# A change to a kernel

A Trainium2 kernel in Tile. Each change is traced through the code before it is run; then its result is given, and at the end why.

## The inputs

From the reference program:

~~~python
D_MODEL = 2048
BATCH = 1
SEQ = 256
DEPTH = 1
HEAD_DIM = 64
ATTN_WIDTH = D_MODEL // 2
N_Q_HEADS = ATTN_WIDTH // HEAD_DIM
N_KV_HEADS = N_Q_HEADS // 4
GQA_GROUP = N_Q_HEADS // N_KV_HEADS
N_BRANCH = 3
CMP_LEN = 32
CMP_STRIDE = 16
CMP_OVERLAP = CMP_LEN // CMP_STRIDE
SLC_LEN = 64
SLC_TOPK = 16
WINDOW = 512
Q_BLOCK = 64
CONV_CHANNELS = D_MODEL - ATTN_WIDTH
CONV_TAPS = 31
D_MIX = ATTN_WIDTH + CONV_CHANNELS
D_FF = ((8 * D_MODEL // 3 + 255) // 256) * 256
FFN_CONV_TAPS = 3
N_BUCKETS = 32
MAX_DISTANCE = 128
NORM_EPS = 1e-6
NEG_INF = -1e30
Q_COLS = ATTN_WIDTH
KV_COLS = N_BRANCH * 2 * N_KV_HEADS * HEAD_DIM
GATE_COLS = N_BRANCH * N_Q_HEADS
CONV_IN_COLS = 2 * CONV_CHANNELS
IN_COLS = Q_COLS + KV_COLS + GATE_COLS + CONV_IN_COLS
CHUNK = 64
Q_BLOCK_2 = 128
EPS = 1e-6
NEG_INF_2 = -1e30
MLA_HEADS = 16
MLA_Q_RANK = 768
MLA_KV_RANK = 512
MLA_NOPE = 128
MLA_ROPE = 64
MLA_V = 128
MLA_QK = MLA_NOPE + MLA_ROPE
ROPE_THETA = 10000.0
DIFF_HEADS = 8
def setup_inputs(seed=0):
    out = dict(first_inputs(seed))
    for name, value in second_inputs(seed + 1).items():
        if name != "x":
            out[name + "_2"] = value
    return out
def setup_inputs(seed=0):
    import zlib
    import numpy as np
    out = dict(_drawn_inputs(seed))
    spreads = {}
    factors = {'mix_norm_g': 3.949,
     'conv_b': 4.287,
     'conv_ln_g': 4.081,
     'conv_ln_b': 8.0,
     'ffn_norm_g': 3.248,
     'ffn_conv_b': 6.289,
     'attn_norm_g_2': 3.416,
     'b_gate_2': 21.687,
     'q_norm_g_2': 8.0,
     'kv_norm_g_2': 8.0,
     'lambda_k2_2': 4.734,
     'diff_norm_g_2': 24.047,
     'ffn_norm_g_2': 11.922,
     'final_norm_g_2': 21.855}
    for name, (base, spread) in spreads.items():
        noise = np.random.default_rng([zlib.crc32(name.encode()), seed]).standard_normal(out[name].shape)
        drawn = base * np.exp(spread * noise) if base else spread * noise
        out[name] = __import__('jax').numpy.asarray(drawn.astype(out[name].dtype))
    for name, factor in factors.items():
        out[name] = (out[name] * factor).astype(out[name].dtype)
    return out
~~~

## The kernel

This version passes the check below. Parts that the changes do not touch are left out, as marked.

~~~python
import math
from collections import deque
import numpy as np
import concourse.bass as bass
import concourse.tile as tile
from concourse import mybir
from concourse.masks import make_identity
F32 = mybir.dt.float32
F32R = mybir.dt.float32r
AF = mybir.ActivationFunctionType
ALU = mybir.AluOpType
AX = mybir.AxisListType
PSUM = bass.MemoryType.PSUM
DRAM = bass.MemoryType.DRAM
P = 128
T = 256
D = 2048
KT = D // P
DFF = 5632
FT = DFF // P
NG = 4
EPS = 1e-6
BIG = 3.0e38
NU = 65
AHEAD = 3
NRAW = 4
# ... lines 27 to 54 left out
class Pipe:
    def __init__(self):
        self.q = deque()
        self.later = []
    def push(self, *stages):
        self.q.append(stages)
    def busy(self):
        return bool(self.q) or any(self.later)
    def step(self):
        now = self.later.pop(0) if self.later else []
        if self.q:
# ... lines 66 to 68 left out
            for k, f in enumerate(unit[1:]):
                while len(self.later) <= k:
                    self.later.append([])
                if f:
                    self.later[k].append(f)
        for f in now:
            f()
    def drain(self):
        while self.busy():
            self.step()
class Acts:
    def __init__(self, pipe):
        self.d = {}
        self.pipe = pipe if callable(pipe) else lambda kt: pipe
    def get(self, kt):
        while kt not in self.d:
            assert self.pipe(kt).busy()
            self.pipe(kt).step()
        return self.d[kt]
    def put(self, kt, hi, lo):
        self.d[kt] = (hi, lo)
def body(tc, A, out, stop=None, dbg=None):
    nc = tc.nc
    pools = []
    def pool(**kw):
        cm = tc.tile_pool(**kw)
        p_ = cm.__enter__()
        pools.append(cm)
        return p_
    keep = pool(name="keep", bufs=1)
    big = pool(name="big", bufs=1)
    strm = pool(name="strm", bufs=4)
    sml = pool(name="sml", bufs=32)
    psA = pool(name="psA", bufs=4, space=PSUM)
    psB = pool(name="psB", bufs=3, space=PSUM)
    psO = pool(name="psO", bufs=1, space=PSUM)
    dram = pool(name="dram", bufs=1, space=DRAM)
    act, dve, pe, pool_e = nc.scalar, nc.vector, nc.tensor, nc.gpsimd
    cnt = [0]
    def nm(s):
        cnt[0] += 1
        return f"{s}{cnt[0]}"
    def U(s="u", dt=F32):
        return big.tile([P, 512], dt, name=nm(s), tag="U", bufs=NU)
    def two(t):
        return t.rearrange("p (a b) -> p a b", a=2)
    def small(s="s"):
        return sml.tile([P, 16], F32, name=nm(s), tag="sm")
    def bank(s="bg"):
        return psB.tile([P, 512], F32, name=nm(s), tag="bg")
    def mm(o, l, r, start=False, stop=False):
        pe.matmul(o, l, r, start=start, stop=stop, skip_group_check=True)
    items = []
    class Item:
        __slots__ = ("loads", "n", "mm", "post", "before", "raw", "hi", "lo", "pre")
    def add(loads, n, mmf, post=None, before=None, pre=None):
        it = Item()
        it.loads, it.n, it.mm, it.post, it.before, it.pre = loads, n, mmf, post, before, pre
        items.append(it)
    def wsrc(w, k0, nk, c0, n):
        return w[k0 * P:(k0 + nk) * P, c0:c0 + n].rearrange("(k p) c -> p k c", p=P)
    def whole(src, nk, n):
        return [(lambda raw: raw[:, :nk * n].rearrange("p (k c) -> p k c", k=nk), src)]
    def xst(acc, x, hi, lo, n, first, last):
        xh, xl = x
        for t in range(2):
            o = acc[t][:, :n]
            l1, l2 = xh[:, t * P:(t + 1) * P], xl[:, t * P:(t + 1) * P]
            mm(o, l1, hi, start=first)
            mm(o, l1, lo)
            mm(o, l2, hi, stop=last)
    def group(w, c0, n, kts, X, post, nk=2, before=None):
        st = {}
        nch = len(kts) // nk
        def mk(j):
            def f(hi, lo):
                if j == 0:
                    st["acc"] = [psA.tile([P, 512], F32, name=nm("acc"), tag="acc")
                                 for _ in range(2)]
                h3 = hi[:, :nk * n].rearrange("p (k c) -> p k c", k=nk)
                l3 = lo[:, :nk * n].rearrange("p (k c) -> p k c", k=nk)
                for kk in range(nk):
                    xst(st["acc"], X.get(kts[j * nk + kk]), h3[:, kk], l3[:, kk], n,
                        j == 0 and kk == 0, j == nch - 1 and kk == nk - 1)
            return f
        for j in range(nch):
            ld = whole(wsrc(w, kts[j * nk], nk, c0, n), nk, n)
            add(ld, nk * n, mk(j), post=(lambda: post(st["acc"])) if j == nch - 1 else None,
                before=before if j == 0 else None)
    pipes = []
    def pump():
        for p_, rate in list(pipes):
            r = rate() if callable(rate) else rate
            for _ in range(r):
                if p_.busy():
                    p_.step()
    state = {"loaded": 0, "split": 0}
    def load_upto(m):
        while state["loaded"] < min(m, len(items)):
            it = items[state["loaded"]]
            if it.pre:
                it.pre()
            it.raw = strm.tile([P, 1024], F32, name=nm("raw"), tag="raw", bufs=NRAW)
            for dst, src in it.loads:
                nc.sync.dma_start(dst(it.raw), src)
            state["loaded"] += 1
    def split_upto(m):
        while state["split"] < min(m, len(items)):
            it = items[state["split"]]
            load_upto(state["split"] + 1)
            it.hi = strm.tile([P, 1024], F32R, name=nm("hi"), tag="hi", bufs=AHEAD + 1)
            it.lo = strm.tile([P, 1024], F32R, name=nm("lo"), tag="lo", bufs=AHEAD + 1)
            n = it.n
            act.copy(it.hi[:, :n], it.raw[:, :n])
            dve.tensor_tensor(it.lo[:, :n], it.raw[:, :n], it.hi[:, :n].bitcast(F32),
                              op=ALU.subtract)
            state["split"] += 1
            it.raw = None
            load_upto(state["split"] + NRAW)
    def run_items(a, b):
        for i in range(a, b):
            it = items[i]
            split_upto(i + 1 + AHEAD)
            if it.before:
                it.before()
            it.mm(it.hi, it.lo)
            it.hi = it.lo = None
            pump()
            if it.post:
                it.post()
    ident = keep.tile([P, P], F32, name="ident")
    make_identity(nc, ident)
    avg = keep.tile([P, P], F32, name="avg")
    pool_e.memset(avg, 1.0 / 1024)
    late = keep.tile([P, 1], F32, name="late")
    gates = keep.tile([P, 2, 48], F32, name="gates")
    kc = keep.tile([P, 4, 16], F32, name="kc")
    nlam = keep.tile([P, 1], F32, name="nlam")
    dg8 = keep.tile([P, 2], F32, name="dg8")
    rstd = keep.tile([P, 2], F32, name="rstd")
    rsq = keep.tile([P, 2], F32, name="rsq")
    rs1 = keep.tile([P, 2], F32, name="rs1")
    xs = [keep.tile([P, D], F32, name=f"xs{t}") for t in range(2)]
    cols = keep.tile([P, 736], F32, name="cols")
    rows = [
        [("mix_norm_g", 0, 16)],
        [("attn_norm_g_2", 0, 16), ("ffn_norm_g", 0, 16), ("ffn_norm_g_2", 0, 16),
         ("q_norm_g_2", 0, 6), ("kv_norm_g_2", 0, 4), ("diff_norm_g_2", 0, 2),
         ("cmp_pos", 0, 32), ("conv_b", 0, 8), ("conv_ln_g", 0, 8), ("conv_ln_b", 0, 8)],
        [("conv_w", 0, 128)],
        [("conv_w", 128, 120)],
        [("ffn_conv_w", 0, 128)],
        [("ffn_conv_w", 128, 128)],
        [("ffn_conv_w", 256, 8), ("ffn_conv_b", 0, 88)],
    ]
    offs, first_col = {}, []
    o_ = 0
    for blk in rows:
        first_col.append(o_)
        for name, r0, n in blk:
            offs.setdefault(name, o_)
            o_ += n
    def col(name, i):
        c = offs[name] + i
        return cols[:, c:c + 1]
    def load_rows(bi, eng):
        v = U("rows")
        o = 0
        for name, r0, n in rows[bi]:
            a = A[name]
            eng.dma_start(v[o:o + n, :P], bass.AP(tensor=a.tensor, offset=a.offset + r0 * P,
                                                  ap=[[P, n], [1, P]]))
            o += n
        return bi, v, o
    def turn_rows(bi, v, n):
        b = bank("rowsT")
        pe.transpose(b[:, :n], v[:n, :P], ident[:n, :n])
        act.copy(cols[:, first_col[bi]:first_col[bi] + n], b[:, :n])
    def bcast_row(eng, dst, a, o, n):
        eng.dma_start(dst, bass.AP(tensor=a.tensor, offset=a.offset + o, ap=[[0, P], [1, n]]))
    def w2d(name):
        a = A[name]
        return a[0] if len(a.shape) == 3 else a
    urgent = Pipe()
    pipes.append((urgent, 1))
    def newton_rstd(r, v, n):
        s = small("sq")
        act.sqrt(s[:, :n], v)
        dve.reciprocal(r, s[:, :n])
        t = small("nt")
        dve.tensor_tensor(t[:, :n], r, r, op=ALU.mult)
        dve.tensor_tensor(t[:, :n], t[:, :n], v, op=ALU.mult)
        dve.tensor_scalar(t[:, :n], t[:, :n], -0.5, 1.5, op0=ALU.mult, op1=ALU.add)
        dve.tensor_tensor(r, r, t[:, :n], op=ALU.mult)
    def mean_sq(ss, ng, n):
        v = small("ms")
        dve.tensor_reduce(v[:, :2], ss[:, :2 * ng].rearrange("p (t g) -> p t g", t=2),
                          axis=AX.X, op=ALU.add)
        dve.tensor_scalar(v[:, :2], v[:, :2], 1.0 / n, EPS, op0=ALU.mult, op1=ALU.add)
        return v
    def turn4(src, c0, c1=None):
        b = bank("tr")
        for kk, c in enumerate((c0, c0 + P if c1 is None else c1)):
            for t in range(2):
                pe.transpose(b[:, kk * T + t * P: kk * T + (t + 1) * P], src[t][:, c:c + P],
                             ident)
        return b
    def turn_split(X, kt, src, c0, gain=None):
        b = turn4(src, c0)
        hi, lo = U("xh", F32R), U("xl", F32R)
        h, l = two(hi), two(lo)
        if gain is None:
            act.copy(hi, b)
            dve.tensor_tensor(lo, b, hi.bitcast(F32), op=ALU.subtract)
        else:
            for kk in range(2):
                act.activation(h[:, kk], two(b)[:, kk], AF.Copy, scale=gain(kt + kk))
            for kk in range(2):
                dve.scalar_tensor_tensor(l[:, kk], two(b)[:, kk], gain(kt + kk),
                                         h[:, kk].bitcast(F32), op0=ALU.mult, op1=ALU.subtract)
        for kk in range(2):
            X.put(kt + kk, h[:, kk], l[:, kk])
    def turn_plain(dst, src, c0, c1=None):
        act.copy(dst, turn4(src, c0, c1))
    def split_into(X, kt, f32tile):
        hi, lo = U("sh", F32R), U("sl", F32R)
        act.copy(hi, f32tile)
        dve.tensor_tensor(lo, f32tile, hi.bitcast(F32), op=ALU.subtract)
        for kk in range(2):
            X.put(kt + kk, two(hi)[:, kk], two(lo)[:, kk])
    def take(acc, scale, s="e", n=512):
        res = []
        for t in range(2):
            u = U(s)
            act.activation(u[:, :n], acc[t][:, :n], AF.Copy, scale=scale[:, t:t + 1])
            res.append(u)
        return res
    def square_sum(src, n, acc):
        j = U("junk")
        act.activation(j[:, :n], src, AF.Square, accum_out=acc)
    def xsl(t, n):
        return xs[t][:, n * 512:(n + 1) * 512]
    def residual(n, ss):
        def post(acc):
            for t in range(2):
                dve.tensor_tensor(xsl(t, n), acc[t], xsl(t, n), op=ALU.add)
            if ss is not None:
                for t in range(2):
                    square_sum(xsl(t, n), 512, ss[:, t * NG + n:t * NG + n + 1])
        return post
    def turn_group(X, n, gain):
        for j in range(2):
            urgent.push(lambda j=j: turn_split(X, 4 * n + 2 * j, xs, n * 512 + j * T, gain))
    def finish_norm(ss):
        v = mean_sq(ss, NG, D)
        newton_rstd(rstd, v[:, :2], 2)
    def boundary(n, ss, X, gain):
        r = residual(n, ss)
        def post(acc):
            r(acc)
            turn_group(X, n, gain)
            if n == NG - 1:
                finish_norm(ss)
        return post
    x_in = A["x"][0]
    xT = Acts(urgent)
    ss1 = small("ss1")
    allk = list(range(KT))
    def load_x(n):
        for t in range(2):
            nc.sync.dma_start(xsl(t, n), x_in[t * P:(t + 1) * P, n * 512:(n + 1) * 512])
    def start_piece(n):
        for j in range(2):
            turn_split(xT, 4 * n + 2 * j, xs, n * 512 + j * T, lambda kt: col("mix_norm_g", kt))
        for t in range(2):
            square_sum(xsl(t, n), 512, ss1[:, t * NG + n:t * NG + n + 1])
    v0 = load_rows(0, act)
    load_x(0)
    turn_rows(*v0)
    vs = [load_rows(bi, pool_e) for bi in (1, 2, 3)]
    pool_e.dma_start(late, A["c_late"])
    start_piece(0)
    w_in = w2d("w_in")
    sigs, us, ys = {}, {}, {}
    conv, attn = Pipe(), Pipe()
    mixT = Acts(lambda kt: conv if kt >= 8 else attn)
    def conv_gate(acc):
        for t in range(2):
            s = sigs[t] = U("sig")
            act.activation(s, acc[t], AF.Sigmoid, scale=rstd[:, t:t + 1])
    def conv_a(j):
        def post(acc):
            uu = []
            for t in range(2):
                u = U("ut")
                dve.scalar_tensor_tensor(u, acc[t], rstd[:, t:t + 1], sigs.pop(t), op0=ALU.mult,
                                         op1=ALU.mult)
                uu.append(u)
            for b in range(2):
                def f(b=b):
                    q = 2 * j + b
                    us[q], ys[q] = U("u"), U("y")
                    turn_plain(us[q], uu, b * T)
                    for k in range(30, -1, -1):
                        conv.push(lambda k=k: conv_tap(q, k))
                    if q == 3:
                        conv_norm()
                urgent.push(f)
        return post
    def conv_tap(q, k):
        u2, y2 = two(us[q]), two(ys[q])
        for kk in range(2):
            f = 2 * q + kk
            w = col("conv_w", k * 8 + f)
            if k == 30:
                act.activation(y2[:, kk], u2[:, kk], AF.Identity, scale=w, bias=col("conv_b", f))
            else:
                s = 30 - k
                dve.scalar_tensor_tensor(y2[:, kk, s:], u2[:, kk, :T - s], w, y2[:, kk, s:],
                                         op0=ALU.mult, op1=ALU.add)
    def conv_norm():
        st = {}
        def mean():
            b = st["m"] = bank("mean")
            for f in range(8):
                mm(b[:, :T], avg, two(ys[f // 2])[:, f % 2], start=f == 0, stop=f == 7)
        def center():
            mb = st.pop("m")[:, :T].unsqueeze(1).broadcast_to([P, 2, T])
            for q in range(4):
                dve.tensor_tensor(two(ys[q]), two(ys[q]), mb, op=ALU.subtract)
                s = st[q] = U("sqc")
                act.activation(s, ys[q], AF.Square)
        def var():
            b = st["v"] = bank("var")
            for f in range(8):
                mm(b[:, :T], avg, two(st[f // 2])[:, f % 2], start=f == 0, stop=f == 7)
        def rs():
            b = st.pop("v")
            v, s = U("v"), U("sd")
            r, t = v[:, T:], s[:, T:]
            dve.tensor_scalar(v[:, :T], b[:, :T], EPS, None, op0=ALU.add)
            act.sqrt(s[:, :T], v[:, :T])
            dve.reciprocal(r, s[:, :T])
            dve.tensor_tensor(t, r, r, op=ALU.mult)
            dve.tensor_tensor(t, t, v[:, :T], op=ALU.mult)
            dve.tensor_scalar(t, t, -0.5, 1.5, op0=ALU.mult, op1=ALU.add)
            dve.tensor_tensor(r, r, t, op=ALU.mult)
            st["r"] = r
        def scale(q):
            rb = st["r"].unsqueeze(1).broadcast_to([P, 2, T])
            y = ys[q]
            dve.tensor_tensor(two(y), two(y), rb, op=ALU.mult)
            for kk in range(2):
                f = 2 * q + kk
                act.activation(two(y)[:, kk], two(y)[:, kk], AF.Silu,
                               scale=col("conv_ln_g", f), bias=col("conv_ln_b", f))
        for f in (mean, center, None, var, rs, None):
            conv.push(f)
        for q in range(4):
            conv.push(lambda q=q: scale(q), lambda q=q: split_into(mixT, 8 + 2 * q, ys[q]))
    kd, V = {}, {}
    qT = {}
    def post_gates(acc):
        for t in range(2):
            act.activation(gates[:, t], acc[t][:, :48], AF.Sigmoid, scale=rstd[:, t:t + 1])
        g0 = gates[:, 0].rearrange("p (h b) -> p h b", b=3)[:, :, 0]
        dve.tensor_scalar(g0, g0, late, None, op0=ALU.mult)
        dve.tensor_scalar(rsq, rstd, 0.125, None, op0=ALU.mult)
    w1t, w2t = {}, {}
    Vc = []
    def load_cmp():
        for i in range(2):
            w1t[i] = [U("w1a"), U("w1b")]
            src = A["cmp_w1"][0, i].rearrange("(l p) c -> p l c", p=P)
            for e in range(2):
                pool_e.dma_start(w1t[i][e].rearrange("p (l c) -> p l c", l=8),
                                 src[:, e * 8:(e + 1) * 8])
            w2t[i] = U("w2")
            pool_e.dma_start(w2t[i][0:64, :64], A["cmp_w2"][0, i])
    def post_cmp(acc):
        e = take(acc, rstd)
        st = {}
        def gather(i):
            def f():
                av = two(turn4(e, i * T))
                X_ = U("cx")
                X4 = X_.rearrange("p (h t) -> p h t", h=4)
                for l in range(2):
                    for hh in range(2):
                        dst = X4[l * 64:(l + 1) * 64, hh::2, :]
                        src = av[hh * 64:(hh + 1) * 64, :, l::2]
                        act.copy(dst, src)
                XA = U("cxa")
                c = offs["cmp_pos"] + i * 16
# ... lines 463 to 470 left out
        def hidden(i):
            def f():
                b = st[("b", i)] = bank("hid")
                o = b[0:64, :60]
                for lp in range(16):
                    e_, m = divmod(lp, 8)
                    xv = st[i][e_].rearrange("p (h n b) -> p h n b", h=4, b=8)
                    w = w1t[i][e_].rearrange("p (l c) -> p l c", l=8)[:, m]
                    mm(o, w, xv[:, :, e_:e_ + 15, m], start=lp == 0, stop=lp == 15)
            return f
        def silu():
            hk_ = st["hk"] = U("hidk")
            act.activation(hk_[0:64, :60], st.pop(("b", 0))[0:64, :60], AF.Silu)
            hv = st["hv"] = U("hidv")
            pool_e.memset(hv[0:64], 0.0)
            h4 = hv.rearrange("p (h g n) -> p h g n", h=4, g=4)
            src = st.pop(("b", 1))[0:64, :60].rearrange("p (h n) -> p h n", h=4)
            for g in range(4):
                act.activation(h4[0:64, :, g, 0:15], src, AF.Silu)
        def outk():
            b = bank("kc")
            for h0 in (0, 64):
                mm(b[h0:h0 + 64, :60], w2t[0][0:64, :64], st["hk"][0:64, :60], start=True,
                   stop=True)
            act.copy(kc[:, :, :15], b[:, :60].rearrange("p (h n) -> p h n", h=4))
# ... lines 496 to 510 left out
        for f in (gather(0), gather(1), hidden(0), hidden(1), silu, None, outk, outv):
            urgent.push(f)
    def post_kv(br):
        def post(acc):
            v = V[br] = U("v")
            k = U("kt")
            for t in range(2):
                act.activation(two(k)[:, t], acc[t][:, :T], AF.Copy, scale=rstd[:, t:t + 1])
                act.activation(two(v)[:, t], acc[t][:, T:], AF.Copy, scale=rstd[:, t:t + 1])
            def f():
                b = two(turn4([two(k)[:, 0], two(k)[:, 1]], 0))
                tiles = kd[br] = [U("kd0"), U("kd1")]
                for hh in range(2):
                    h0, h1 = hh * 64, 64 - hh * 64
                    k3 = two(tiles[hh])
                    act.copy(k3[h0:h0 + 64], b[h0:h0 + 64])
                    act.copy(k3[h1:h1 + 64], b[h0:h0 + 64])
            urgent.push(f)
        return post
    gsc = dram.tile([16, P, 384], F32, name="gsc")
    Mt, grp = {}, {}
    def bias_rows():
# ... lines 533 to 536 left out
        def f():
            b = bank("g")
            mm(b[0:16, :384], r[0:32, :16], t[0:32, :384], start=True, stop=True)
            dve.tensor_tensor(m[0:16, :384], b[0:16, :384], m[0:16, :384], op=ALU.add)
            pool_e.dma_start(gsc, m[0:16, :384].unsqueeze(1).broadcast_to([16, P, 384]))
        for k in range(4):
            urgent.push(None)
        urgent.push(f)
    def load_M(hk):
        if hk > 3 or hk in Mt:
            return
        g_ = gsc[:, :, :]
        Mt[hk] = []
        for e in range(2):
            m = U("M")
            src = bass.AP(tensor=g_.tensor, offset=g_.offset + (4 * hk + 2 * e) * P * 384 + 127,
                          ap=[[383, P], [P * 384, 2], [1, T]])
            pool_e.dma_start(two(m), src)
            Mt[hk].append(m)
    def softmax_part(src, bias, dst, nmx, sums):
        dve.tensor_tensor_reduce(dst, src, bias, -1.0, BIG, op0=ALU.add, op1=ALU.min,
                                 accum_out=nmx)
        act.activation(dst, dst, AF.Exp, bias=nmx, scale=-1.0, accum_out=sums)
    def turn_probs(p_, s):
        b = bank("pt")
        pe.transpose(b[:, 0:P], p_[:, T:384], ident)
        pe.transpose(b[:, P:T], p_[:, 0:P], ident)
        pe.transpose(b[:, T:384], p_[:, P:T], ident)
        act.copy(s[:, :384], b[:, :384])
    def nsa_unit(hq, br):
# ... lines 567 to 570 left out
        def qk():
# ... lines 572 to 577 left out
            K = two(kd[br][hk % 2])[p0:p0 + 64, hk // 2]
            b = bank("s")
            mm(b[:, 0:T], q[:, P:], K, start=True, stop=True)
            mm(b[:, T:T + P], q[:, :P], K[:, :P], start=True, stop=True)
            M = two(Mt[hk][g // 2])[:, g % 2]
            pt = st["p"] = U("p")
            mx, sm = small("mx"), small("sm")
            nb = 2 - br
            j = nb - 1
            if br == 0:
                K_ = kc[p0:p0 + 64, hk]
                mm(b[:, 384:399], q[:, P:], K_[:, :15], start=True, stop=True)
                mm(b[:, 400:407], q[:, :P], K_[:, :7], start=True, stop=True)
                pc = grp[hk]["pc"][:, :T].rearrange("p (t g n) -> p t g n", t=2, g=4)
            softmax_part(b[:, 0:T], M, pt[:, 0:T], mx[:, nb + j:nb + j + 1],
                         sm[:, nb + j:nb + j + 1])
            softmax_part(b[:, T:384], M[:, P:], pt[:, T:384], mx[:, j:j + 1], sm[:, j:j + 1])
            if br == 0:
                softmax_part(b[:, 384:399], M[:, 31:T:16], pc[:, 1, g, :15], mx[:, 2:3],
                             sm[:, 2:3])
                softmax_part(b[:, 400:407], M[:, 159:T:16], pc[:, 0, g, :7], mx[:, 0:1],
                             sm[:, 0:1])
            st["sm"] = sm
            def norm():
                rg = small("rg")
                dve.reciprocal(rg[:, :2 * nb], sm[:, :2 * nb])
                r3 = rg[:, :2 * nb].rearrange("p (t b) -> p t b", t=2)
                c0 = hq * 3 + 2 * br
                dve.tensor_tensor(r3, r3, gates[:, :, c0:c0 + nb], op=ALU.mult)
                dve.tensor_scalar(pt[:, 0:T], pt[:, 0:T], rg[:, nb + j:nb + j + 1], None,
                                  op0=ALU.mult)
                dve.tensor_scalar(pt[:, T:384], pt[:, T:384], rg[:, j:j + 1], None, op0=ALU.mult)
                if br == 0:
                    dve.tensor_scalar(pc[:, 1, g, :15], pc[:, 1, g, :15], rg[:, 2:3], None,
                                      op0=ALU.mult)
                    dve.tensor_scalar(pc[:, 0, g, :7], pc[:, 0, g, :7], rg[:, 0:1], None,
                                      op0=ALU.mult)
            norm()
        def tr():
            s = st["pt"] = U("pts")
            turn_probs(st.pop("p"), s)
        def av():
            G = grp[hk]
            first = G["o"] is None
            if first:
                G["o"] = psO.tile([P, 512], F32, name=nm("o"), tag="o")
            o = two(G["o"])
            s = st.pop("pt")
            v = two(V[br])
            c = slice(g * 64, (g + 1) * 64)
            cv = slice(hk * 64, (hk + 1) * 64)
            mm(o[:, 0, c], s[:, 0:P], v[:, 0, cv], start=first)
            mm(o[:, 1, c], s[:, P:T], v[:, 0, cv])
            mm(o[:, 1, c], s[:, T:384], v[:, 1, cv])
        if not (br == 1 and g == 3):
            return [qk, tr, av]
        def av_pc():
            av()
            b = bank("pct")
            pc = grp[hk]["pc"]
            for t in range(2):
                pe.transpose(b[:, t * P:(t + 1) * P], pc[:, t * P:(t + 1) * P], ident)
            s = st["pct"] = U("pcts")
            act.copy(s[:, :T], b[:, :T])
        def pcav():
            o = two(grp[hk]["o"])
            s = st.pop("pct")
            v = two(Vc[hk // 2])[:, hk % 2]
            for t in range(2):
                mm(o[:, t], s[:, t * P:(t + 1) * P], v, stop=t == 1)
            e = st["o"] = U("oe")
            act.copy(e, grp.pop(hk)["o"])
        def otr():
            e = two(st.pop("o"))
            turn_split(mixT, 2 * hk, [e[:, 0], e[:, 1]], 0)
        return [qk, tr, av_pc, pcav, otr]
    def post_q(j):
        def post(acc):
            e = take(acc, rsq)
            for b in range(2):
                def f(b=b):
                    hk = 2 * j + b
                    qT[hk] = U("q")
                    turn_plain(qT[hk], e, b * T)
                    for hq in range(4 * hk, 4 * hk + 4):
                        for br in range(2):
                            attn.push(*nsa_unit(hq, br))
                urgent.push(f)
        return post
    for j in range(2):
        group(w_in, 3632 + j * 512, 512, allk, xT, conv_gate)
        group(w_in, 2608 + j * 512, 512, allk, xT, conv_a(j))
    for n in (1, 2, 3):
        items[2 * n].pre = lambda n=n: load_x(n)
        def bef(n=n):
            start_piece(n)
            if n == 3:
                finish_norm(ss1)
        items[2 * n - 1].before = bef
    items[8].before = lambda: [turn_rows(*v) for v in vs]
    items[10].before = bias_rows
    items[15].before = lambda: pipes.append((conv, lambda: RATE["conv"]))
    items[26].before = load_cmp
    RATE = {"conv": 2, "attn": 2}
    group(w_in, 2560, 48, allk, xT, post_gates, nk=16)
    group(w_in, 1024, 512, allk, xT, post_cmp)
    group(w_in, 1536, 512, allk, xT, post_kv(0))
    group(w_in, 2048, 512, allk, xT, post_kv(1))
    group(w_in, 0, 512, allk, xT, post_q(0),
          before=lambda: (load_M(0), pipes.append((attn, lambda: RATE["attn"]))))
    group(w_in, 512, 512, allk, xT, post_q(1))
    w_out = w2d("w_out")
    xT2 = Acts(urgent)
    ss2 = small("ss2")
    vf = []
    for n in range(NG):
        group(w_out, n * 512, 512, list(range(0, 4)), mixT, residual(n, None),
              before=(lambda: vf.extend(load_rows(bi, pool_e) for bi in (4, 5, 6)))
              if n == 0 else None)
    for n in range(NG):
        group(w_out, n * 512, 512, list(range(8, 16)), mixT, residual(n, None),
              before=(lambda: [turn_rows(*v) for v in vf]) if n == 2 else None)
    for n in range(NG):
        group(w_out, n * 512, 512, list(range(4, 8)), mixT,
              boundary(n, ss2, xT2, lambda kt: col("ffn_norm_g", kt)))
    hidT = Acts(urgent)
    sil = {}
    def taps3(src, y, f0):
        t2, y2 = two(src), two(y)
        for kk in range(2):
            f = f0 + kk
            c = lambda k: col("ffn_conv_w", k * 88 + f)
            act.activation(y2[:, kk], t2[:, kk], AF.Identity, scale=c(2),
                           bias=col("ffn_conv_b", f))
        for k, s in ((1, 1), (0, 2)):
            for kk in range(2):
                f = f0 + kk
                dve.scalar_tensor_tensor(y2[:, kk, s:], t2[:, kk, :T - s],
                                         col("ffn_conv_w", k * 88 + f), y2[:, kk, s:],
                                         op0=ALU.mult, op1=ALU.add)
    def ffn1_post(blk, gate):
        def post(acc):
            e = take(acc, rstd)
            for b in range(2):
                st = {}
                def f(b=b, st=st):
                    y = st["y"] = U("yf")
                    taps3(turn4(e, b * T), y, (44 if gate else 0) + 4 * blk + 2 * b)
                    if gate:
                        act.activation(y, y, AF.Silu)
                        sil[b] = y
                urgent.push(f)
                def g(b=b, st=st):
                    y = st["y"]
                    dve.tensor_tensor(y, y, sil.pop(b), op=ALU.mult)
                    split_into(hidT, 4 * blk + 2 * b, y)
                if not gate:
                    urgent.push(g)
        return post
    w_up = w2d("w_up")
    for blk in range(11):
        group(w_up, DFF + blk * 512, 512, allk, xT2, ffn1_post(blk, True))
        group(w_up, blk * 512, 512, allk, xT2, ffn1_post(blk, False))
    xT3 = Acts(urgent)
    ss3, ss4 = small("ss3"), small("ss4")
    w_down = w2d("w_down")
    gainb = {}
    def load_gain(name, n):
        g = gainb[n] = U("gb")
        bcast_row(nc.sync, g, A[name], n * 512, 512)
    def normed(n, ssa, ssb):
        def post(acc):
            g = gainb.pop(n)
            for t in range(2):
                dve.tensor_tensor(xsl(t, n), acc[t], xsl(t, n), op=ALU.add)
                square_sum(xsl(t, n), 512, ssa[:, t * NG + n:t * NG + n + 1])
            for t in range(2):
                dve.tensor_tensor(xsl(t, n), xsl(t, n), g, op=ALU.mult)
                if ssb is not None:
                    square_sum(xsl(t, n), 512, ssb[:, t * NG + n:t * NG + n + 1])
        return post
    def end_block1():
        v = mean_sq(ss3, NG, D)
        newton_rstd(rs1, v[:, :2], 2)
        w = small("w")
# ... lines 763 to 770 left out
        def fix(t):
            dve.tensor_scalar(xs[t], xs[t], rs1[:, t:t + 1], None, op0=ALU.mult)
        urgent.push(lambda: fix(0))
        urgent.push(lambda: fix(1))
    def down1(n):
        nr = normed(n, ss3, ss4)
        def post(acc):
            nr(acc)
            turn_group(xT3, n, lambda kt: col("attn_norm_g_2", kt))
            if n == NG - 1:
                end_block1()
        return post
    for n in range(NG):
        group(w_down, n * 512, 512, list(range(FT)), hidT, down1(n),
              before=lambda n=n: load_gain("final_norm_g", n))
    MS = 1.0 / math.sqrt(192.0)
    DS = 1.0 / math.sqrt(128.0)
# ... lines 788 to 791 left out
    mla, dif = Pipe(), Pipe()
    cqT, ckvT, ymT, ydT, mgT = Acts(urgent), Acts(urgent), Acts(mla), Acts(dif), Acts(urgent)
    B2 = {}
    def load_b2():
# ... lines 796 to 810 left out
        dve.tensor_scalar(dg8, cols[:, c:c + 2], 1.0 - LAMBDA0, None, op0=ALU.mult)
    def rope(dst, src, nh):
        cs = two(B2["cs"])[:, :, :P].rearrange("p t (k h c) -> p t k h c", k=2, h=2)
        s5 = src.rearrange("p t n (h c) -> p t n h c", h=2)
        d5 = dst.rearrange("p t n (h c) -> p t n h c", h=2)
        t_ = U("rt")
        t5 = t_[:, :4 * nh * 32].rearrange("p (t n h c) -> p t n h c", t=2, n=nh, h=2)
# ... lines 818 to 823 left out
        for t in range(2):
            dve.tensor_tensor(dst[:, t], dst[:, t],
                              t5[:, t].rearrange("p n h c -> p n (h c)"), op=ALU.add)
    def post_c(i):
        def post(acc):
            n = 320 if i == 2 else 512
            for t, c in enumerate(take(acc, rstd, "c", n)):
                craw[t][i] = c
                if i == 0:
                    square_sum(c, 512, ssq[:, 2 * t:2 * t + 1])
                elif i == 1:
                    square_sum(c[:, :T], T, ssq[:, 2 * t + 1:2 * t + 2])
                    square_sum(c[:, T:], T, sskv[:, 2 * t:2 * t + 1])
                else:
                    square_sum(c[:, :T], T, sskv[:, 2 * t + 1:2 * t + 2])
            if i == 2:
                chain()
        return post
    def chain():
# ... lines 843 to 846 left out
        def sc():
            for t in range(2):
                q, kv = r[:, t:t + 1], r[:, 2 + t:3 + t]
                for i, a, b, s in ((0, 0, 512, q), (1, 0, T, q), (1, T, 512, kv), (2, 0, T, kv)):
                    c = craw[t][i][:, a:b]
                    dve.tensor_scalar(c, c, s, None, op0=ALU.mult)
        urgent.push(sc)
        for j in range(5):
            i, c0 = divmod(j * T, 512)
            X, kt, g = (cqT, 2 * j, "q_norm_g_2") if j < 3 else (ckvT, 2 * (j - 3), "kv_norm_g_2")
            urgent.push(lambda X=X, kt=kt, g=g, i=i, c0=c0: turn_split(
                X, kt, [craw[0][i], craw[1][i]], c0, lambda k: col(g, k)))
        def kpe():
            kr = U("kr")
            src, dst = U("kp"), U("kq")
            s3 = src[:, :P].rearrange("p (t n c) -> p t n c", t=2, n=1)
            d4 = dst[:, :T].rearrange("p (t n c) -> p t n c", t=2, n=2)
            for t in range(2):
                dve.tensor_copy(s3[:, t, 0], craw[t][2][:, T:T + 64])
            rope(d4[:, :, 0:1], s3, 1)
            dve.tensor_copy(d4[:, :, 1:2], d4[:, :, 0:1])
            def g():
                b = bank("kr")
                for t in range(2):
                    pe.transpose(b[:, t * P:(t + 1) * P], dst[:, t * P:(t + 1) * P], ident)
                act.copy(kr[:, :T], b[:, :T])
                B2["kr"] = kr
            urgent.push(g)
        urgent.push(kpe)
    group(win2, 0, 512, allk, xT3, post_c(0), before=load_b2)
    group(win2, 512, 512, allk, xT3, post_c(1))
    group(win2, 1024, 320, allk, xT3, post_c(2))
    sg, bg = {}, {}
    def gate_group(br, n):
        def before():
            b = bg[(br, n)] = U("bgt")
            bcast_row(nc.sync, b, A["b_gate_2"], br * D + n * 512, 512)
        def post(acc):
            b = bg.pop((br, n))
            for t in range(2):
                s = U("sg")
                dve.scalar_tensor_tensor(s, acc[t], rstd[:, t:t + 1], b, op0=ALU.mult,
                                         op1=ALU.add)
                act.activation(s, s, AF.Sigmoid)
                sg[(br, n, t)] = s
        group(win2, 7488 + br * D + n * 512, 512, allk, xT3, post, before=before)
    gate_group(0, 0)
    pipes.append((mla, 1))
    uq, ukv = w2d("w_uq_2"), w2d("w_ukv_2")
    hp = {}
    def post_uq(p):
        def post(acc):
            h = hp[p] = {}
            e = [U("uq"), U("uq")]
            r = U("ur")
            r4 = r[:, :T].rearrange("p (t n c) -> p t n c", t=2, n=2)
            for t in range(2):
                act.activation(e[t][:, :384], acc[t][:, :384], AF.Copy, scale=MS)
            def f():
                qn = h["qn"] = U("qn")
                turn_plain(qn, e, 0, 192)
                for t in range(2):
                    src = e[t][:, :384].rearrange("p (n c) -> p n c", n=2)[:, :, P:]
                    dve.tensor_copy(r[:, T + t * P:T + (t + 1) * P].rearrange(
                        "p (n c) -> p n c", n=2), src)
                rope(r4, r[:, T:].rearrange("p (t n c) -> p t n c", t=2, n=2), 2)
            def g():
                qr = h["qr"] = U("qr")
                b = bank("qr")
                for t in range(2):
                    pe.transpose(b[:, t * P:(t + 1) * P], r[:, t * P:(t + 1) * P], ident)
                act.copy(qr[:, :T], b[:, :T])
            urgent.push(f)
            urgent.push(g)
        return post
    def post_ukv(p):
        def post(acc):
            h = hp[p]
            k, v = U("kt"), U("vm")
            h["v"] = v
            for t in range(2):
                a = two(acc[t])
                act.copy(two(k)[:, t].rearrange("p (h c) -> p h c", h=2), a[:, :, :P])
                act.copy(two(v)[:, t].rearrange("p (h c) -> p h c", h=2), a[:, :, P:])
            def f():
                kn = h["kn"] = U("kn")
                turn_plain(kn, [two(k)[:, 0], two(k)[:, 1]], 0)
                yb = {}
                for hh in range(2):
                    mla.push(*mla_head(p, hh, yb))
            urgent.push(f)
        return post
    def mla_head(p, hh, yb):
        st = {}
        p0 = hh * 64
        def qk():
            h = hp[p]
            b = bank("ms")
# ... lines 945 to 958 left out
            for t, o0, n in ((1, 0, T), (0, T, P)):
                dve.tensor_scalar(pt[:, o0:o0 + n], pt[:, o0:o0 + n], r[:, t:t + 1], None,
                                  op0=ALU.mult)
        def tr():
            s = st["pt"] = U("mpts")
            turn_probs(st.pop("p"), s)
        def av():
            s = st.pop("pt")
            v = two(hp[p]["v"])
            o = psO.tile([P, 512], F32, name=nm("mo"), tag="o")
            c = slice(hh * P, (hh + 1) * P)
            mm(o[:, :T], v[:, 0, c], s[:, :T], start=True)
            mm(o[:, P:T], v[:, 1, c], s[:, T:384], stop=True)
            if hh == 0:
                yb["h"], yb["l"] = U("ymh", F32R), U("yml", F32R)
            hi, lo = two(yb["h"])[:, hh], two(yb["l"])[:, hh]
            act.copy(hi, o[:, :T])
            dve.tensor_tensor(lo, o[:, :T], hi.bitcast(F32), op=ALU.subtract)
            ymT.put(2 * p + hh, hi, lo)
        return [qk, tr, av]
    for p in range(8):
        group(uq, p * 384, 384, list(range(6)), cqT, post_uq(p))
        group(ukv, p * 512, 512, list(range(4)), ckvT, post_ukv(p))
    for n in range(1, NG):
        gate_group(0, n)
    w_mla = w2d("w_mla_proj_2")
    mg = {}
    def post_mla(n):
        def post(acc):
            for t in range(2):
                m = mg[(n, t)] = sg.pop((0, n, t))
                dve.tensor_tensor(m, acc[t], m, op=ALU.mult)
        return post
    for n in range(NG):
        group(w_mla, n * 512, 512, allk, ymT, post_mla(n))
    pipes.append((dif, 1))
    dp = {}
    def post_dq(p, key, sc):
        def post(acc):
            e = take(acc, sc)
            h = dp.setdefault(p, {})
            h[key] = [U(key), U(key)]
            for b in range(2):
                urgent.push(lambda b=b: turn_plain(h[key][b], e, b * T))
        return post
    def post_dv(p):
        def post(acc):
            h = dp[p]
            h["dv"] = take(acc, rstd, "dv")
            h["ss"] = small("dss")
            h["o"] = [None, None]
            for hh in range(2):
                dif.push(*diff_head(p, hh))
        return post
    def diff_head(p, hh):
        st = {}
        hd = 2 * p + hh
        def qk(m):
            def f():
                h = dp[p]
# ... lines 1019 to 1043 left out
            return f
        def tr():
            s = st["pt"] = U("dpts")
            turn_probs(st.pop(0), s)
        def av():
            h = dp[p]
            s = st.pop("pt")
            v = h["dv"]
            o = psO.tile([P, 512], F32, name=nm("do"), tag="o")
            c = slice(hh * T, (hh + 1) * T)
            mm(o[:, :T], s[:, 0:P], v[0][:, c], start=True, stop=True)
            mm(o[:, T:], s[:, P:T], v[0][:, c], start=True)
            mm(o[:, T:], s[:, T:384], v[1][:, c], stop=True)
            e = h["o"][hh] = U("doe")
            act.copy(e, o)
            for t in range(2):
                square_sum(two(e)[:, t], T, h["ss"][:, 2 * hh + t:2 * hh + t + 1])
        def norm():
            h = dp[p]
            v = small("dvv")
            dve.tensor_scalar(v[:, :4], h["ss"][:, :4], 1.0 / T, EPS, op0=ALU.mult, op1=ALU.add)
            r = small("dr")
            newton_rstd(r[:, :4], v[:, :4], 4)
            for h_ in range(2):
                for t in range(2):
                    e = two(h["o"][h_])[:, t]
                    dve.tensor_scalar(e, e, r[:, 2 * h_ + t:2 * h_ + t + 1], None, op0=ALU.mult)
        def out_(h_):
            def f():
                e = two(dp[p]["o"][h_])
                turn_split(ydT, 4 * p + 2 * h_, [e[:, 0], e[:, 1]], 0,
                           lambda kt: dg8[:, kt % 2:kt % 2 + 1])
            return f
        if hh == 0:
            return [qk(0), qk(1), None, tr, None, av]
        return [qk(0), qk(1), None, tr, None, av, None, norm, None, out_(0), out_(1)]
    for p in range(4):
        group(win2, 1344 + p * 512, 512, allk, xT3, post_dq(p, "dq", rsq))
        group(win2, 3392 + p * 512, 512, allk, xT3, post_dq(p, "dk", rstd))
        group(win2, 5440 + p * 512, 512, allk, xT3, post_dv(p))
    for n in range(NG):
        gate_group(1, n)
    w_dif = w2d("w_diff_proj_2")
    def post_dif(n):
        def post(acc):
            ms = [mg.pop((n, t)) for t in range(2)]
            for t in range(2):
                s = sg.pop((1, n, t))
                dve.tensor_tensor(s, acc[t], s, op=ALU.mult)
                dve.tensor_tensor(ms[t], s, ms[t], op=ALU.add)
            for b in range(2):
                urgent.push(lambda b=b: turn_split(mgT, 4 * n + 2 * b, ms, b * T))
        return post
    for n in range(NG):
        group(w_dif, n * 512, 512, allk, ydT, post_dif(n))
    xT4 = Acts(urgent)
    ss5 = small("ss5")
    w_out2 = w2d("w_out_2")
    for n in range(NG):
        group(w_out2, n * 512, 512, allk, mgT,
              boundary(n, ss5, xT4, lambda kt: col("ffn_norm_g_2", kt)))
    hidT2 = Acts(urgent)
    w_g, w_u = w2d("w_ffn_gate_2"), w2d("w_ffn_up_2")
    def ffn2_gate(acc):
        for t in range(2):
            s = sil[t] = U("t")
            act.activation(s, acc[t], AF.Silu, scale=rstd[:, t:t + 1])
    def ffn2_up(blk):
        def post(acc):
            hs = []
            for t in range(2):
                s = sil.pop(t)
                dve.scalar_tensor_tensor(s, acc[t], rstd[:, t:t + 1], s, op0=ALU.mult,
                                         op1=ALU.mult)
                hs.append(s)
            for b in range(2):
                urgent.push(lambda b=b: turn_split(hidT2, 4 * blk + 2 * b, hs, b * T))
        return post
    for blk in range(11):
        group(w_g, blk * 512, 512, allk, xT4, ffn2_gate)
        group(w_u, blk * 512, 512, allk, xT4, ffn2_up(blk))
    ss6 = small("ss6")
    w_dn2 = w2d("w_ffn_down_2")
    o2 = out[0]
    def down2(n):
        nr = normed(n, ss6, None)
        def post(acc):
            nr(acc)
            if n == NG - 1:
                v = mean_sq(ss6, NG, D)
                newton_rstd(rstd, v[:, :2], 2)
                for k in range(NG):
                    for t in range(2):
                        r = rstd[:, t:t + 1]
                        if t == 0:
                            dve.tensor_scalar(xsl(t, k), xsl(t, k), r, None, op0=ALU.mult)
                        else:
                            act.activation(xsl(t, k), xsl(t, k), AF.Copy, scale=r)
                        (nc.sync if t == 0 else nc.scalar).dma_start(
                            o2[t * P:(t + 1) * P, k * 512:(k + 1) * 512], xsl(t, k))
        return post
    for n in range(NG):
        group(w_dn2, n * 512, 512, list(range(FT)), hidT2, down2(n),
              before=lambda n=n: load_gain("final_norm_g_2", n))
    run_items(0, len(items) if stop is None else stop)
    if dbg:
        dbg(locals())
    for cm in reversed(pools):
        cm.__exit__(None, None, None)
_INS = ["x", "rel_bias", "mix_norm_g", "w_in", "cmp_pos", "cmp_w1", "cmp_w2", "conv_w", "conv_b",
# ... lines 1154 to 1158 left out
def kernel(**inputs):
# ... lines 1160 to 1163 left out
    src = {k: np.ascontiguousarray(inputs[k]) for k in _INS}
    src.update(host_constants())
    for name, a in src.items():
        arrays[f"in_{name}"] = a
        args[name] = nc.dram_tensor(f"in_{name}", a.shape, mybir.dt.from_np(a.dtype),
                                    kind="ExternalInput").ap()
    out = nc.dram_tensor("out_0", (1, T, D), F32, kind="ExternalOutput").ap()
    with tile.TileContext(nc) as tc, tc.manual_schedule():
        body(tc, args, out)
    r = _run(nc, [arrays], core_ids=[0])
    return r.results[0]["out_0"]
~~~

## The check

Each version is built for the chip and then run in the instruction-level simulator with its race detector on. The run must end, and the outputs must be finite and agree with the reference within bounds. A version can fail by a data race, a semaphore race, a deadlock, NaN or inf, wrong values, a read of memory that it has not written, or a refusal by the build. The simulator fills memory that was never written with NaN and refuses most reads of bytes that still belong to an earlier tile. Tile gives a tile its slot at its first write; tiles of one tag take their slots in the order in which the code first writes them, while other ready work may be reordered; a deadlock over slots is found when the kernel is built.

## Change 1, to the kernel above

~~~diff
--- before.py
+++ after.py
@@ -124,6 +124,7 @@
     def add(loads, n, mmf, post=None, before=None, pre=None):
         it = Item()
         it.loads, it.n, it.mm, it.post, it.before, it.pre = loads, n, mmf, post, before, pre
+        it.raw = None
         items.append(it)
     def wsrc(w, k0, nk, c0, n):
         return w[k0 * P:(k0 + nk) * P, c0:c0 + n].rearrange("(k p) c -> p k c", p=P)
@@ -157,7 +158,7 @@
                 before=before if j == 0 else None)
     pipes = []
     def pump():
-        for p_, rate in list(pipes):
+        for p_, rate in list(reversed(pipes)):
             r = rate() if callable(rate) else rate
             for _ in range(r):
                 if p_.busy():
@@ -168,10 +169,16 @@
             it = items[state["loaded"]]
             if it.pre:
                 it.pre()
-            it.raw = strm.tile([P, 1024], F32, name=nm("raw"), tag="raw", bufs=NRAW)
+            if it.raw is None:
+                it.raw = strm.tile([P, 1024], F32, name=nm("raw"), tag="raw", bufs=NRAW)
+                for dst, src in it.loads:
+                    nc.sync.dma_start(dst(it.raw), src)
+            state["loaded"] += 1
+    def load_early(its):
+        for it in its:
+            it.raw = U("raw")
             for dst, src in it.loads:
-                nc.sync.dma_start(dst(it.raw), src)
-            state["loaded"] += 1
+                act.dma_start(dst(it.raw), src)
     def split_upto(m):
         while state["split"] < min(m, len(items)):
             it = items[state["split"]]
@@ -334,16 +341,13 @@
     xT = Acts(urgent)
     ss1 = small("ss1")
     allk = list(range(KT))
-    def load_x(n):
+    def load_x(a, n):
         for t in range(2):
-            nc.sync.dma_start(xsl(t, n), x_in[t * P:(t + 1) * P, n * 512:(n + 1) * 512])
-    def start_piece(n):
-        for j in range(2):
-            turn_split(xT, 4 * n + 2 * j, xs, n * 512 + j * T, lambda kt: col("mix_norm_g", kt))
-        for t in range(2):
-            square_sum(xsl(t, n), 512, ss1[:, t * NG + n:t * NG + n + 1])
+            nc.sync.dma_start(xs[t][:, a:a + n], x_in[t * P:(t + 1) * P, a:a + n])
+    def start_piece(j):
+        turn_split(xT, 2 * j, xs, j * T, lambda kt: col("mix_norm_g", kt))
     v0 = load_rows(0, act)
-    load_x(0)
+    load_x(0, T)
     turn_rows(*v0)
     vs = [load_rows(bi, pool_e) for bi in (1, 2, 3)]
     pool_e.dma_start(late, A["c_late"])
@@ -630,16 +634,16 @@
             mm(o[:, 1, c], s[:, P:T], v[:, 0, cv])
             mm(o[:, 1, c], s[:, T:384], v[:, 1, cv])
         if not (br == 1 and g == 3):
-            return [qk, tr, av]
-        def av_pc():
-            av()
+            return [qk, None, tr, None, av]
+        def pctr():
             b = bank("pct")
             pc = grp[hk]["pc"]
             for t in range(2):
                 pe.transpose(b[:, t * P:(t + 1) * P], pc[:, t * P:(t + 1) * P], ident)
             s = st["pct"] = U("pcts")
             act.copy(s[:, :T], b[:, :T])
-        def pcav():
+        def av_all():
+            av()
             o = two(grp[hk]["o"])
             s = st.pop("pct")
             v = two(Vc[hk // 2])[:, hk % 2]
@@ -650,7 +654,7 @@
         def otr():
             e = two(st.pop("o"))
             turn_split(mixT, 2 * hk, [e[:, 0], e[:, 1]], 0)
-        return [qk, tr, av_pc, pcav, otr]
+        return [qk, None, tr, pctr, av_all, None, otr]
     def post_q(j):
         def post(acc):
             e = take(acc, rsq)
@@ -667,19 +671,27 @@
     for j in range(2):
         group(w_in, 3632 + j * 512, 512, allk, xT, conv_gate)
         group(w_in, 2608 + j * 512, 512, allk, xT, conv_a(j))
+    items[1].pre = lambda: load_x(T, T)
     for n in (1, 2, 3):
-        items[2 * n].pre = lambda n=n: load_x(n)
-        def bef(n=n):
-            start_piece(n)
-            if n == 3:
-                finish_norm(ss1)
-        items[2 * n - 1].before = bef
+        items[2 * n].pre = lambda n=n: load_x(n * 512, 512)
+    for j in range(1, 8):
+        items[j - 1].before = lambda j=j: start_piece(j)
+    def start_norm(n):
+        for t in range(2):
+            square_sum(xsl(t, n), 512, ss1[:, t * NG + n:t * NG + n + 1])
+        if n == 3:
+            finish_norm(ss1)
+    for n in range(4):
+        urgent.push(None)
+        urgent.push(lambda n=n: start_norm(n))
     items[8].before = lambda: [turn_rows(*v) for v in vs]
     items[10].before = bias_rows
     items[15].before = lambda: pipes.append((conv, lambda: RATE["conv"]))
     items[26].before = load_cmp
     RATE = {"conv": 2, "attn": 2}
-    group(w_in, 2560, 48, allk, xT, post_gates, nk=16)
+    ig = len(items)
+    group(w_in, 2560, 48, allk, xT, post_gates, nk=8)
+    items[16].before = lambda: load_early(items[ig:ig + 2])
     group(w_in, 1024, 512, allk, xT, post_cmp)
     group(w_in, 1536, 512, allk, xT, post_kv(0))
     group(w_in, 2048, 512, allk, xT, post_kv(1))
~~~

### Trace

1. Hunks in the diff's order.
 - `add` sets `it.raw = None`; the slot is already in `__slots__`.
 - `pump` walks `pipes` in reverse.
 - `load_upto` allocates a `raw` tile only if `it.raw is None`. New `load_early` puts an item's bytes in a tag `U` tile by `act.dma_start`.
 - `load_x(a, n)` takes columns, `start_piece(j)` handles 256 columns (kt 2j, 2j+1), and the square sums leave it. The first load is 256 columns.
 - In `nsa_unit`, stages become `[qk, None, tr, None, av]` and, for the last unit, `[qk, None, tr, pctr, av_all, None, otr]`. This touches tags `bg`, `o` and `U`.
 - Scheduling: `items[1].pre`, befores on items 0 to 6, `start_norm` through `urgent`, gates with `nk=8`, and `items[16].before` calling `load_early`.

2. Item numbering. Each 512-column `w_in` group has 8 items: 0–7 `conv_gate`, 8–15 `conv_a(0)`, 16–23 `conv_gate`, 24–31 `conv_a(1)`. So `ig` = 32 and gates take items 32 and 33 (one item before). `items[16]` had no other `before`; 8, 10, 15 and 26 are unaffected since they lie below 32.

3. Does `load_early` come before `load_upto` reaches item 32? In item 16, `split_upto(20)` runs first and ends in `load_upto(24)`. Items 32 and 33 are therefore unloaded, and `load_early` sets their `raw`. When split reaches 29, `load_upto(33)` meets item 32, finds `it.raw` set, skips the DMA and counts it. No second load, and no lost one.

4. Shapes. `nk * n` = 8·48 = 384, and the U tile is 512 columns wide. `raw[:, :384]` is written in full and `act.copy(it.hi[:, :n], it.raw[:, :n])` reads exactly 384. `wsrc(w, kts[8*j], 8, 2560, 48)` covers rows 0–1023, then 1024–2047. In `mk`, start is set at j=0, kk=0 and stop at j=1, kk=7, so all 16 kt accumulate once. The DMA is issued from ACT, which the Trainium skill's DMA page names as a hardware-descriptor issuer; a plain f32 copy with no cast is within its rules.

5. Column loads of x. `load_x(0, T)` gives columns 0–255 and `start_piece(0)` reads 0–255. Item 0 calls `split_upto(4)`, whose loads reach item 8, so the pres of items 1, 2, 4, 6 run: 256–511, 512–1023, 1024–1535, 1536–2047. Only afterwards does `it.before()` call `start_piece(1)`, reading 256–511. Every later piece finds its columns written. All of x is covered with no gap.

6. Is each kt put before its matmul? Item j needs kt 2j and 2j+1. `items[j - 1].before` runs piece j for j = 1 to 7; piece 0 runs up front. Item 7 uses piece 7 from item 6. `X.get` never enters its loop here, so `urgent` is not stepped by it.

7. Is `rstd` written before `conv_gate` reads it? The eight urgent entries are None, norm 0, None, norm 1, None, norm 2, None, norm 3. `urgent` is otherwise empty when `run_items` starts, and `pump` steps it once per item. Item 1 takes norm 0, items 3 and 5 norms 1 and 2, and item 7 norm 3 with `finish_norm(ss1)`. In `run_items`, `pump()` stands before `it.post()`, so item 7's post reads a finished `rstd` with exactly zero pumps to spare. All eight `ss1` columns are written by then. The None entries rely on `step`, partly left out, but `bias_rows` and `conv_norm` already push None.

8. Attention stage timing. A unit begun at step s runs stage i at step s+i; a None still extends `later` through the while loop, so the offset holds. Eight units per hk begin at s to s+7. `av` runs at s+4 to s+10, `pctr` at s+10, `av_all` at s+11, `otr` at s+13. The next group's first `av` is at s+12.
 - `pc` is last written and normalised at s+6 (g=3, br=0), before `pctr`.
 - `st["pct"]` is set in `pctr` and popped in `av_all`; `st["pt"]` is set by `tr` at s+9 and popped by `av` inside `av_all`.
 - `psO` has one buffer: `act.copy(e, grp.pop(hk)["o"])` at s+11 frees it before s+12 asks for it.
 - The starting matmul remains the first in its bank, and no other group opens there before the copy. Unwritten `pc` columns depend on left-out lines, which the diff does not alter.

9. Banks of `psB` (3). `qk`, `tr`, `pctr` and `otr` each read out their bank within the function. Held ones: `hid` 0 and 1, from items 44–46, when the conv queue holds only taps, which need no bank, and attn is empty. For conv, 124 taps at two per pump put `mean` and `center` in one pump; `var` is held to the next pump's `rs`. Attn's banks between them cycle through the other two. No point has three held.

10. Reversed pump. Build-time appends make the run list urgent, mla, dif, then conv and attn. Consumers now precede `urgent` in a pump, so could one run before its producer? Attn, mla and most conv work are pushed from inside urgent functions after their operands are emitted; conv's norm entries are pushed there too, behind the taps they need in the conv queue. `dif` is pushed in `post_dv`, but `dq` and `dk` turns were queued 16 and 8 items earlier and urgent drains one per item. `kr` comes from `chain`, partly left out, well before the first mla head.

11. The asserts in `Acts.get`. Attn gets hk 0 and 1 at pumps 66 and 67; `get(0)` occurs at item 74 with attn busy or kt 0 present (14 steps from 67, `otr` at the 14th). hk 2 and 3 arrive at pumps 74 and 75, long before the kt 4–7 groups. conv has its norm queued at item 33, before `get(8)` at item 82. ymT and ydT are separated from their last pushes by 24 and 32 gate items.

12. U slots, 65. At item 16 the live set is about 16 xT plus a handful, so two early tiles wait on nothing later. At item 73: xT 16, us/ys at most 8, V, kd and Vc 8, qT and e about 6, M 4, p and pts about 6 (two more than before), pc, pct, oe and outputs about 6: near 54. The tight FFN stretch (44 hidT + 16 xT2 plus temporaries) has only `urgent` busy, so the reversal leaves its order intact. No wait on a slot freed only by later work was found.

13. Weighing. No ordering, shape or slot fault emerged. The riskiest new access is the read of `rstd` by `conv_gate` at item 7, closed by `pump()` preceding `it.post()` and by the eight-entry count. The next is the single `o` bank, closed by s+11 before s+12. What remains is slot pressure in partly left-out lines. The forecast is a pass.

Verdict before the run: it passes the check (chance of passing: 88 in 100).

### Result

The version passed the check.

## Why change 1 passed

A near version deadlocked:

~~~text
DeadlockException: Deadlock detected!
Tile o465_2512 (needed by I-2513, InstMatmult from kernel.py::120) is waiting for a slot of tag 'o' of pool 'psO' (bufs=1); all of that tag's slots are held by o391_2188.
Tile raw480_2562 (needed by I-2563, InstDMACopy from kernel.py::175) is waiting for a slot of tag 'raw' of pool 'strm' (bufs=4); all of that tag's slots are held by raw403_2230, raw420_2308, raw440_2392, raw459_2475.
If the tiles on a line above must be live at the same time, raise bufs= for their tag or give some of them another tag.
  line 1183, in kernel: with tile.TileContext(nc) as tc, tc.manual_schedule():
~~~

From that version to this one:

~~~diff
--- before.py
+++ after.py
@@ -636,6 +636,5 @@
         if not (br == 1 and g == 3):
             return [qk, None, tr, None, av]
-        def av_pc():
-            av()
+        def pctr():
             b = bank("pct")
             pc = grp[hk]["pc"]
@@ -644,5 +643,6 @@
             s = st["pct"] = U("pcts")
             act.copy(s[:, :T], b[:, :T])
-        def pcav():
+        def av_all():
+            av()
             o = two(grp[hk]["o"])
             s = st.pop("pct")
@@ -655,5 +655,5 @@
             e = two(st.pop("o"))
             turn_split(mixT, 2 * hk, [e[:, 0], e[:, 1]], 0)
-        return [qk, None, tr, None, av_pc, None, pcav, None, otr]
+        return [qk, None, tr, pctr, av_all, None, otr]
     def post_q(j):
         def post(acc):
~~~

The easiest place to break is the single bank behind `psO = pool(name="psO", bufs=1, space=PSUM)`. Let the eight units of one `hk` start at steps s to s+7. The last unit's list `[qk, None, tr, pctr, av_all, None, otr]` runs `av_all` at s+11, and its `act.copy(e, grp.pop(hk)["o"])` is the bank's last reader. The next group's first unit starts at s+8, and its `av` at index 4 opens a new `o` at s+12, one step later.

The near version returned `[qk, None, tr, None, av_pc, None, pcav, None, otr]`. There `av_pc` ran at s+11 but `pcav`, with the copy, at s+13. The next `av` asked for its bank at s+12, ahead of the copy that frees the old one. The message names this: `o465_2512`, needed by `InstMatmult`, waits for tag `o`, held by `o391_2188`. The `raw480_2562` line is likely a consequence: stuck matmuls keep the weight tiles from moving on.

The rule is in the message and code: one buffer per tag and, under `tc.manual_schedule()`, each engine in written order, so whatever the old tile's last reader depends on, on the engine of the next tile's first writer, must be written before that writer. Splitting off `pctr` and placing `av()` inside `av_all` does that. In the kernel before the change, `pcav` and the next `av` both fell on s+10, with `pcav` appended to `later` first. Build-time deadlock leaves no program for a chip.

The trace in hindsight. The forecast was right. Step 8 decided it: `av_all` at s+11 and the next group's first `av` at s+12 recount correctly from the printed stage lists, and that is the margin the near version lacked. Two clauses are false, and neither touches the verdict. In step 5, `load_upto(8)` covers items 0 to 7, so the loads do not reach item 8. In step 9, the conv queue at items 44–46 does not hold only taps: by step 11's own count the norm entries were queued behind them at pump 33, and only taps are stepped there because the 124 taps last until pump 78. Recounted as sound: item 32 for `ig`, norm 3 at pump 7, `otr` on the 14th attn step, 24 and 32 gate items. The pass settles, for the simulator, the `psB` bank doubt of step 9 and the slot doubt of step 12, whose "near 54" was an estimate. Steps 7 and 8 lean on `step`, and steps 9, 10 and 12 on other partly left-out code.

To carry over. When None stages or new stages are put into a software pipeline whose units share a one-buffer PSUM tag, recount the step of the old tile's last reader against the step of the next group's first write.
